# A change to a kernel

A Trainium2 kernel in raw Bass. Each change is traced through the code before it is run; then its result is given, and at the end why.

## The inputs

From the reference program:

~~~python
D_MODEL = 1024
BATCH = 1
SEQ = 512
DEPTH = 1
CHUNK = 64
SSD_HEADS = 8
SSD_HEAD_DIM = 64
SSD_WIDTH = SSD_HEADS * SSD_HEAD_DIM
SSD_GROUPS = 2
SSD_STATE = 128
CONV_WIDTH = 4
XBC_WIDTH = SSD_WIDTH + 2 * SSD_GROUPS * SSD_STATE
HGRN_HEADS = 4
HGRN_HEAD_DIM = 128
HGRN_WIDTH = HGRN_HEADS * HGRN_HEAD_DIM
HGRN_BLOCK = 32
MIX_WIDTH = SSD_WIDTH + HGRN_WIDTH
IN_WIDTH = SSD_WIDTH + XBC_WIDTH + SSD_HEADS + 4 * HGRN_WIDTH
N_EXPERT_GROUPS = 4
EXPERTS_PER_GROUP = 4
N_EXPERTS = N_EXPERT_GROUPS * EXPERTS_PER_GROUP
TOP_K = 2
EXPERT_DIM = 256
EPS = 1e-6
kernel_name = "hymba_ssd_hgrn2_hmoe_trunk"
_drawn_inputs = setup_inputs
def setup_inputs(seed: int = 0) -> dict:
    key = jax.random.key(seed)
    ks = jax.random.split(key, 24)
    f32 = jnp.float32
    nrm = lambda k, shp, sc: jax.random.normal(k, shp, f32) * sc
    dt0 = jnp.exp(jax.random.uniform(ks[5], (DEPTH, SSD_HEADS), f32, math.log(1e-3), math.log(1e-1)))
    return {
        "x": nrm(ks[0], (BATCH, SEQ, D_MODEL), 1.0),
        "norm_mix_w": 1.0 + nrm(ks[1], (DEPTH, D_MODEL), 0.02),
        "w_in": nrm(ks[2], (DEPTH, D_MODEL, IN_WIDTH), D_MODEL ** -0.5),
        "conv_w": nrm(ks[3], (DEPTH, CONV_WIDTH, XBC_WIDTH), CONV_WIDTH ** -0.5),
        "conv_b": nrm(ks[4], (DEPTH, XBC_WIDTH), 0.02),
        "dt_bias": dt0 + jnp.log(-jnp.expm1(-dt0)),
        "a_log": jnp.log(jax.random.uniform(ks[6], (DEPTH, SSD_HEADS), f32, 1.0, 16.0)),
        "d_skip": 1.0 + nrm(ks[7], (DEPTH, SSD_HEADS), 0.1),
        "ssd_norm_w": 1.0 + nrm(ks[8], (DEPTH, SSD_WIDTH), 0.02),
        "hgrn_lb_logits": nrm(ks[9], (DEPTH, HGRN_WIDTH), 0.1),
        "hgrn_norm_w": 1.0 + nrm(ks[10], (DEPTH, HGRN_WIDTH), 0.02),
        "w_out": nrm(ks[11], (DEPTH, MIX_WIDTH, D_MODEL), MIX_WIDTH ** -0.5),
        "norm_ffn_w": 1.0 + nrm(ks[12], (DEPTH, D_MODEL), 0.02),
        "router_group": nrm(ks[13], (DEPTH, D_MODEL, N_EXPERT_GROUPS), D_MODEL ** -0.5),
        "router_expert": nrm(ks[14], (DEPTH, D_MODEL, N_EXPERTS), D_MODEL ** -0.5),
        "w_gate": nrm(ks[15], (DEPTH, N_EXPERTS, D_MODEL, EXPERT_DIM), D_MODEL ** -0.5),
        "w_up": nrm(ks[16], (DEPTH, N_EXPERTS, D_MODEL, EXPERT_DIM), D_MODEL ** -0.5),
        "w_down": nrm(ks[17], (DEPTH, N_EXPERTS, EXPERT_DIM, D_MODEL), EXPERT_DIM ** -0.5),
        "final_norm_w": 1.0 + nrm(ks[18], (D_MODEL,), 0.02),
    }
def setup_inputs(seed=0):
    import zlib
    import numpy as np
    out = dict(_drawn_inputs(seed))
    spreads = {}
    factors = {'ssd_norm_w': 3.103, 'hgrn_norm_w': 3.097, 'norm_ffn_w': 2.897, 'final_norm_w': 2.906}
    for name, (base, spread) in spreads.items():
        noise = np.random.default_rng([zlib.crc32(name.encode()), seed]).standard_normal(out[name].shape)
        drawn = base * np.exp(spread * noise) if base else spread * noise
        out[name] = __import__('jax').numpy.asarray(drawn.astype(out[name].dtype))
    for name, factor in factors.items():
        out[name] = (out[name] * factor).astype(out[name].dtype)
    return out
~~~

## The kernel

This version passes the check below. Parts that the changes do not touch are left out, as marked.

~~~python
from contextlib import ExitStack
import concourse.bass as bass
from concourse import mybir
ALU = mybir.AluOpType
ACT = mybir.ActivationFunctionType
AX_X = mybir.AxisListType.X
F32 = mybir.dt.float32
F32R = mybir.dt.float32r
BF16 = mybir.dt.bfloat16
F16 = mybir.dt.float16
I32 = mybir.dt.int32
U32 = mybir.dt.uint32
P = 128
UNIT = 2048
# ... lines 15 to 17 left out
NO_SLOT = 2048
# ... lines 19 to 21 left out
        self.eng, self.sem, self.n = eng, sem, 0
# ... lines 23 to 26 left out
    def link(self, ins):
        self.mark(ins)
        self.eng.wait_ge(self.sem, self.n)
    def sync(self, n=None):
        self.eng.wait_ge(self.sem, self.n if n is None else n)
def trunk(nc, x, norm_mix_w, w_units, w_dt, conv_w, conv_b, dt_bias, a_log, d_skip, ssd_norm_w, hgrn_lb_logits,
          hgrn_norm_w, norm_ffn_w, router_group, router_expert, w_gate_up, w_down, final_norm_w, out):
    _, T, D = x.shape
    TT = T // P
    KD = D // P
# ... lines 37 to 42 left out
    HH = HW // P
# ... lines 44 to 47 left out
    G = router_group.shape[2]
    NE = w_gate_up.shape[0]
# ... lines 50 to 52 left out
    UC = UNIT // KD
# ... lines 54 to 57 left out
    first = {"f": cf, "q": cq, "i": ci, "g": cg, "z": cz, "x": cx}
# ... lines 59 to 61 left out
    n_in = len(units)
    units += [("o", j * UC) for j in range(D // UC)]
    n_front = len(units)
# ... lines 65 to 89 left out
             ("unit", (U["g"][1], (1,))), ("ssd_out", 3), ("hg_norm", 0), ("gate", 3)]
    order = [(what, (n, (0, 1)) if what == "unit" and isinstance(n, int) else n) for what, n in order]
# ... lines 92 to 97 stand in the diff
        def sem(name):
            return ctx.enter_context(nc.semaphore(name))
        raw = sb("raw", [P, RAW, UNIT])
        wh = sb("wh", [P, SPL, UNIT], F32R)
        wl = sb("wl", [P, SPL, UNIT], F32R)
# ... lines 103 to 105 left out
        X = sb("X", [P, TT, D])
        arena = sb("arena", [P, 23552])
        ident = sb("ident", [P, P])
# ... lines 109 to 131 left out
        def part(n):
            a = ofs[0]
            ofs[0] += n
            return arena[:, a:a + n]
# ... lines 136 to 152 left out
        S = part(W)
# ... lines 154 to 161 left out
        sz = X[:, :, 0:SW]
        xres = arena[:, TT * D:2 * TT * D].rearrange("p (t n) -> p t n", t=TT)
        ofs[0] = 0
        raw_a = [raw[:, 0, :], raw[:, 1, :]]
        raw_b = [raw[:, 2, :], part(UNIT)]
# ... lines 167 to 195 stand in the diff
        assert ofs[0] <= 23552
        wch, wcl = acth[:, 0:UNIT], actl[:, 0:UNIT]
        gth = [acth[:, UNIT + b * D:UNIT + (b + 1) * D] for b in range(2)]
        gtl = [actl[:, UNIT + b * D:UNIT + (b + 1) * D] for b in range(2)]
        bank = [ctx.enter_context(nc.psum_tensor(f"bank{i}", [P, 512], F32)) for i in range(8)]
# ... lines 201 to 208 left out
        dve_step = sem("dve_step")
# ... lines 210 to 219 left out
        wl_ok = sem("wl_ok")
# ... lines 221 to 281 left out
        e2_in = sem("e2_in")
        e2_ok = sem("e2_ok")
# ... lines 284 to 293 stand in the diff
        wha_ok = sem("wha_ok")
        whb_ok = sem("whb_ok")
        whc_ok = sem("whc_ok")
        wla_ok = sem("wla_ok")
        wlb_ok = sem("wlb_ok")
        wlc_ok = sem("wlc_ok")
# ... lines 300 to 305 left out
        hl_ok = sem("hl_ok")
        dn = sem("dn")
# ... lines 308 to 333 stand in the diff
        def split_by(eng, u):
            if u < SPL:
                eng.wait_ge(wlp_ok, u + 1)
            else:
                eng.wait_ge(wl_ok, u - SPL + 1)
        block = ctx.enter_context(nc.Block())
        @block.sync
        def _(sp):
            for tt in range(TT):
                sp.dma_start(X[:, tt, :], x[0, tt * P:(tt + 1) * P, :]).then_inc(x_in[tt], 16)
                if tt == 1:
                    sp.dma_start(bc[:, :], norm_mix_w[0:1, :].broadcast_to([P, D])).then_inc(bc_in, 16)
            sp.dma_start(dtw[:, :], w_dt).then_inc(dtw_in, 16)
            sp.dma_start(raw[:, 0, :], front_src(0)).then_inc(raw_in[0], 16)
# ... lines 348 to 355 left out
            ):
                sp.dma_start(dst, src).then_inc(const_in, 16)
                n += 1
            assert n == CONSTS
            for u in range(1, n_front):
                if u == RAW:
                    sp.wait_ge(h_ok, TT)
                    sp.dma_start(bc[:, 0:SW], ssd_norm_w[0:1, :].broadcast_to([P, SW])).then_inc(mixw_in, 16)
                    sp.dma_start(bc[:, SW:SW + HW], hgrn_norm_w[0:1, :].broadcast_to([P, HW])).then_inc(mixw_in, 16)
                if u >= RAW:
                    split_by(sp, u - RAW)
                sp.dma_start(raw[:, u % RAW, :], front_src(u)).then_inc(raw_in[u % RAW], 16)
            sp.wait_ge(hg_ev, TT)
            sp.dma_start(xres, x[0].rearrange("(t p) n -> p t n", p=P)).then_inc(xres_in, 16)
            sp.wait_ge(yg_ok, TT)
# ... lines 371 to 402 stand in the diff
                        .then_inc(pair_in[tt][c], 16)
            for tt in range(TT):
                sp.wait_ge(fin_ok, tt + 1)
                sp.dma_start(out[0, tt * P:(tt + 1) * P, :], xres[:, tt, :]).then_inc(out_st, 16)
            sp.wait_ge(out_st, 16 * TT)
        @block.gpsimd
        def _(pool):
            ch = Chain(pool, pool_step)
            gp = nc.gpsimd
            gp.memset(eps[:, 0:1], EPS)
            gp.memset(eps[:, 1:2], 4 * EPS).then_inc(eps_ok, 1)
# ... lines 414 to 434 left out
            gp.memset(reset[:, 1, :].rearrange("p (n c) -> p n c", c=P)[:, :, 0:1], 0.0).then_inc(const_ok, 1)
            pool.wait_ge(dtw_h, 1)
            gp.tensor_tensor(dtwl[:, :], dtw[:, :], dtwh[:, :].bitcast(F32), ALU.subtract).then_inc(dtw_l, 1)
            for u in range(SPL):
                pool.wait_ge(wh_ok, u + 1)
                gp.tensor_tensor(wl[:, u % SPL, :], raw[:, u % RAW, :], wh[:, u % SPL, :].bitcast(F32),
                                 ALU.subtract).then_inc(wlp_ok, 1)
            for n in range(2):
                pool.wait_ge(mixw_in, 32)
                pool.wait_ge(ev_dve, evacuated(unit_end[U["g"][n]] - 1)[1])
                c = slice(n * UC, (n + 1) * UC)
                gp.tensor_tensor(sg[:, :, c], sg[:, :, c],
# ... lines 447 to 512 stand in the diff
                pool.wait_ge(whb_ok, h + 1)
# ... lines 514 to 521 stand in the diff
            return ap.rearrange("p (m s c) -> p m s c", s=2, c=BLK)
        @block.scalar
        def _(act):
# ... lines 525 to 527 left out
            def round_unit(u):
                act.wait_ge(raw_in[u % RAW], 16 * (u // RAW + 1))
                if u >= SPL:
                    act.wait_ge(grp, unit_end[u - SPL])
                sc.activation(wh[:, u % SPL, :], raw[:, u % RAW, :], ACT.Copy).then_inc(wh_ok, 1)
            def root(dst, sums, scale, e=0):
                return sc.activation(dst, sums, ACT.Sqrt, scale=scale, bias=eps[:, e:e + 1])
            def round_turned(done, tt):
                for i in (2 * tt, 2 * tt + 1):
                    act.wait_ge(tr_ok, done + i + 1)
                    half = i % 2
                    dst = acth[:, :].rearrange("p (k t) -> p k t", k=KD)[:, 4 * half:4 * half + 4, tt * P:(tt + 1) * P]
                    sc.activation(dst, bank[i][:, :].rearrange("p (k t) -> p k t", k=4), ACT.Copy).then_inc(ah_ok, 1)
# ... lines 541 to 557 left out
            for what, n in order:
# ... lines 559 to 628 left out
                elif what == "hg_scores":
# ... lines 630 to 632 left out
                    dst = sct[:, i % 2, :].rearrange("p (h t) -> p h t", h=HH)
                    src = bank[4][:, :].rearrange("p (h t) -> p h t", h=HH)
# ... lines 635 to 644 left out
                elif what == "conv_t":
                    j = n
                    act.wait_ge(cv_t, j + 1)
                    src = bank[7 if j % 2 else 2][:, :].rearrange("p (t n) -> p t n", t=TT)
                    dst = xs[:, :, j * P:(j + 1) * P] if j < 4 else btok[:, :, (j - 4) * P:(j - 3) * P]
# ... lines 650 to 671 left out
            def turned_half(tt):
                act.wait_ge(h2_tr, 2 * tt + 2)
                act.wait_ge(lg_t, tt - 1)
                sc.activation(h2t[:, tt % 2, 512:1024], bank[3 + 2 * (tt % 2)][:, :], ACT.Copy).then_inc(h2_evb, 1)
            def store_normed(tt):
                act.wait_ge(h2_ok, tt + 1)
                act.dma_start(h2_dram[tt * P:(tt + 1) * P, :], X[:, tt, :]).then_inc(h2_st, 16)
            for t in range(0, TT, 2):
# ... lines 680 to 683 left out
                root(st[:, 5, t:t + 2], st[:, 0, t:t + 2], 1.0 / D).then_inc(std_ok, 1)
# ... lines 685 to 688 left out
            turned_half(2)
# ... lines 690 to 711 stand in the diff
            sc.activation(r1[:, 4], r1[:, 3], ACT.Exp).then_inc(e2_ok, 1)
            ch.link(sc.activation(dec[:, 0, 0:1], ident[:, 0:1], ACT.Silu))
            def round_tokens(step, b):
# ... lines 715 to 759 stand in the diff
                ch.link(sc.activation(X[:, tt, :], xres[:, tt, :], ACT.Square, accum_out=st[:, 0, tt:tt + 1]))
                root(st[:, 5, tt:tt + 1], st[:, 0, tt:tt + 1], 1.0 / D).then_inc(fsd_ok, 1)
        @block.vector
        def _(dve):
            ve = nc.vector
            ch = Chain(dve, dve_step)
            def rest_turned(done, tt):
                for i in (2 * tt, 2 * tt + 1):
                    dve.wait_ge(ah_ok, done + i + 1)
                    half = i % 2
                    ks = slice(4 * half, 4 * half + 4)
                    dst = actl[:, :].rearrange("p (k t) -> p k t", k=KD)[:, ks, tt * P:(tt + 1) * P]
                    hi = acth[:, :].rearrange("p (k t) -> p k t", k=KD)[:, ks, tt * P:(tt + 1) * P].bitcast(F32)
                    ve.tensor_tensor(dst, bank[i][:, :].rearrange("p (k t) -> p k t", k=4), hi,
                                     ALU.subtract).then_inc(al_ok, 1)
            def split_unit(u):
                dve.wait_ge(wh_ok, u + 1)
                ve.tensor_tensor(wl[:, u % SPL, :], raw[:, u % RAW, :], wh[:, u % SPL, :].bitcast(F32),
                                 ALU.subtract).then_inc(wl_ok, 1)
# ... lines 779 to 797 left out
            for what, n in order:
                if what == "unit":
# ... lines 800 to 804 left out
                    for j in parts:
                        src = bank[g % 2]
# ... lines 807 to 829 left out
                        elif kind in "gz":
# ... lines 831 to 833 left out
                            dst = (sg if kind == "g" else sz)[:, t2, c0:c0 + UC]
# ... lines 835 to 1072 left out
            ve.tensor_tensor(r4[:, 0], lgg, r1[:, 0].unsqueeze(2).broadcast_to([P, TT, G]),
                             ALU.subtract).then_inc(ge_in, 1)
            pick = r16[:, 0].rearrange("p t (g j) -> p t g j", g=G)
            ch.link(ve.tensor_tensor(pick, lge, ghot.unsqueeze(3).broadcast_to([P, TT, G, EG]), ALU.mult))
            ch.link(ve.tensor_reduce(ing, pick.rearrange("p t g j -> p t j g"), AX_X, ALU.add))
            first_max(ing, r1[:, 1], hot1, r4[:, 2], r4[:, 3], r1[:, 5])
            ch.link(ve.scalar_tensor_tensor(rest, hot1, NEG, ing, ALU.mult, ALU.add))
# ... lines 1080 to 1173 stand in the diff
            ch.link(ve.tensor_scalar(r1[:, 7], r1[:, 4], 1.0, None, ALU.add))
            ch.link(ve.tensor_tensor(r1[:, 7], r1[:, 7], r1[:, 6], ALU.mult))
# ... lines 1176 to 1197 left out
        def _(pe):
            te = nc.tensor
# ... lines 1200 to 1264 left out
            for what, n in order:
# ... lines 1266 to 1326 left out
                elif what == "conv_t":
                    j = n
                    pe.wait_ge(cv_ok, j + 1)
                    src = conv_at(j)
# ... lines 1331 to 1422 left out
            for tt in range(TT + 1):
                dst = bank[6][:, tt * NE:(tt + 1) * NE]
                for t2 in range(tt):
                    ins = te.matmul(dst, onesb, mb[:, t2, :], start=(t2 == 0), stop=(tt == TT and t2 == TT - 1))
                if tt < TT:
# ... lines 1428 to 1446 stand in the diff
                uh = wh[:, slot, :].rearrange("p (k n) -> p k n", k=kh)
                ul = wl[:, slot, :].rearrange("p (k n) -> p k n", k=kh)
                for k in ks:
                    kt = slot * kh + k
# ... lines 1451 to 1455 left out
            def gate_up_a1(step, b):
                pe.wait_ge(gl_ok, step * 2 + 4)
                pe.wait_ge(hid_ok, step)
                pe.wait_ge(wla_ok, step * 2 + 1)
                gate_up(b, 0, (0, 1), True, False)
# ... lines 1461 to 1473 stand in the diff
                    gate_up_a1(step + 1, o)
                pe.wait_ge(hid_ok, step + 2)
                pe.wait_ge(hl_ok, step + 1)
                for k in range(2):
                    ins = te.transpose(bank[4][:, k * P:(k + 1) * P], hid[:, k * P:(k + 1) * P], ident[:, :])
                ins.then_inc(hid_tr, 1)
                if ahead1:
                    gate_up_a2(step + 1, o)
                pe.wait_ge(hl_ok, step + 2)
                pe.wait_ge(wlc_ok, step * 2 + 2)
                c3h = wch.rearrange("p (k n) -> p k n", k=2)
                c3l = wcl.rearrange("p (k n) -> p k n", k=2)
                for h in range(2):
                    pe.wait_ge(y0_ok if h == 0 else y1_ok, step + 1)
                    terms = []
                    for k in range(2):
                        c, n = slice(k * P, (k + 1) * P), slice(h * 512, (h + 1) * 512)
# ... lines 1491 to 1513 stand in the diff
def kernel(**inputs):
    import numpy as np
# ... lines 1516 to 1529 left out
    down = sent["w_down"][0]
# ... lines 1531 to 1542 left out
~~~

## The check

Each version is built for the chip and then run in the instruction-level simulator with its race detector on. The run must end, and the outputs must be finite and agree with the reference within bounds. A version can fail by a data race, a semaphore race, a deadlock, NaN or inf, wrong values, a read of memory that it has not written, or a refusal by the build. The simulator fills memory that was never written with NaN and refuses most reads of bytes that still belong to an earlier tile.

## Change 1, to the kernel above

~~~diff
--- before.py
+++ after.py
@@ -92,6 +92,9 @@
     CONSTS = 6
     RAW = 3
     SPL = 2
+    WSETS = 3
+    HGB = 4
+    YB = 4
     with ExitStack() as ctx:
         def sb(name, shape, dt=F32):
             return ctx.enter_context(nc.sbuf_tensor(name, shape, dt))
@@ -167,29 +170,31 @@
         raw_c = [part(UNIT)]
         ofs[0] = 2 * TT * D
         raw_c += [part(UNIT)]
-        hg = part(2 * D).rearrange("p (b n) -> p b n", b=2)
-        ysb = part(2 * D).rearrange("p (b n) -> p b n", b=2)
+        raw_a += [part(UNIT)]
+        raw_b += [part(UNIT)]
+        raw_c += [part(UNIT)]
+        hg = [X[:, j, :] for j in range(HGB)]
         h2t = part(2 * D).rearrange("p (b n) -> p b n", b=2)
-        onehot = part(TT * P // 2).bitcast(F16).rearrange("p (t s) -> p t s", t=TT)
-        vals = part(TT * NE).bitcast(F16).rearrange("p (t e c) -> p t e c", t=TT, c=2)
-        vale = part(TT).bitcast(F16).rearrange("p (t c) -> p t c", t=TT)
+        ysb = [h2t[:, 0, :], h2t[:, 1, :], part(D), part(D)]
+        onehot = part(2 * TT * P // 2).bitcast(F16).rearrange("p (c t s) -> p c t s", c=2, t=TT)
+        vals = part(2 * TT * NE).bitcast(F16).rearrange("p (c t i e) -> p c t i e", c=2, t=TT, i=2)
         sil = part(FE)
         hid = part(FE)
         iota1 = part(P)
         iotai = part(P).bitcast(I32)
-        tokc = part(TT)
+        tokc = part(2 * TT).rearrange("p (t i) -> p t i", i=2)
         prio = part(EG)
         lg = part(TT * (G + NE)).rearrange("p (t n) -> p t n", t=TT)
         lgf = h2t[0:G + NE, 0, 0:T]
         r4 = part(12 * TT * 4).rearrange("p (i t n) -> p i t n", i=12, t=TT)
         r1 = part(12 * TT).rearrange("p (i t) -> p i t", i=12)
-        r16 = part(5 * TT * NE).rearrange("p (i t n) -> p i t n", i=5, t=TT)
+        r16 = part(6 * TT * NE).rearrange("p (i t n) -> p i t n", i=6, t=TT)
+        slot = part(2 * TT).rearrange("p (c t) -> p c t", c=2)
         mb = part(TT * NE // 2).bitcast(BF16).rearrange("p (t n) -> p t n", t=TT)
         before = part(P // 2).bitcast(BF16)
         onesb = part(P // 2).bitcast(BF16)
-        gix = part(2).bitcast(I32)
+        gix = part(NE).bitcast(I32)
         six = part(NE).bitcast(I32)
-        sixe = part(2).bitcast(I32)
         rnd = part(4)
         rounds = part(1).bitcast(I32)
         pairs = [arena[:, a:a + 2 * D].rearrange("p (c n) -> p c n", c=2) for a in (0, 2 * D, 8 * D, 10 * D)]
@@ -284,10 +289,9 @@
         m_ok = sem("m_ok")
         pos_mm = sem("pos_mm")
         routed = sem("routed")
-        y_free = sem("y_free")
-        q_ok = sem("q_ok")
-        ix_mm = sem("ix_mm")
-        ix_ok = sem("ix_ok")
+        tab_q = sem("tab_q")
+        tab_mm = sem("tab_mm")
+        tab_ok = sem("tab_ok")
         g_tr = sem("g_tr")
         gh_ok = sem("gh_ok")
         gl_ok = sem("gl_ok")
@@ -308,26 +312,33 @@
         y0_ok = sem("y0_ok")
         y1_ok = sem("y1_ok")
         next_ok = sem("next_ok")
-        six_ok = sem("six_ok")
         pool_tick = sem("pool_tick")
         res_ok = sem("res_ok")
         fsd_ok = sem("fsd_ok")
         fin_ok = sem("fin_ok")
-        ra_in, rb_in, rc_in, gat_in, sca_out = ([sem(f"{n}{b}") for b in range(2)]
-                                                for n in ("ra_in", "rb_in", "rc_in", "gat_in", "sca_out"))
+        ra_in, rb_in, rc_in = ([sem(f"{n}{b}") for b in range(WSETS)] for n in ("ra_in", "rb_in", "rc_in"))
+        gat_in = [sem(f"gat_in{j}") for j in range(HGB)]
+        sca_out = [sem(f"sca_out{j}") for j in range(YB)]
         pair_in = [[sem(f"pair_in{t}_{c}") for c in range(2)] for t in range(TT)]
         h2_dram = nc.dram_tensor("h2_dram", (T, D), F32, kind="Internal").ap()
         pairs_dram = nc.dram_tensor("pairs_dram", (2 * T, D), F32, kind="Internal").ap()
         AHEAD_DVE = ((gl_ok, 2), (hl_ok, 1), (hid_ok, 1), (y1_ok, 1))
-        PAIRS = NE // 2
         CAP = 112
         MOST = (T + CAP - 1) // CAP
-        def expert_rounds(eng, body):
+        IN_SET = [(NE - w + WSETS - 1) // WSETS for w in range(WSETS)]
+        PER_Y = NE // YB
+        def later_rounds(eng, body):
             eng.wait_ge(routed, 1)
             n = eng.value_load(rounds[0:1, 0:1], min_val=1, max_val=MOST)
-            with eng.Fori(0, n) as r:
-                body(r, r * NE)
+            with eng.If(n > 1):
+                with eng.Fori(1, n) as r:
+                    body(r, r * NE)
             return n
+        def set_uses(r, e):
+            return r * IN_SET[e % WSETS] + e // WSETS + 1
+        def y_free(eng, r, e, first_round):
+            if e >= YB or not first_round:
+                eng.wait_ge(sca_out[e % YB], (r * PER_Y + e // YB) * 16)
         def front_src(u):
             kind, c = units[u]
             return w_units[((co if kind == "o" else 0) + c) // UC]
@@ -371,32 +382,43 @@
             sp.dma_start(bc[:, :], norm_ffn_w[0:1, :].broadcast_to([P, D])).then_inc(bc2_in, 16)
             sp.dma_start(rt[:, :, 0:G], router_group[0].rearrange("(k p) n -> p k n", p=P)).then_inc(rt_in, 16)
             sp.dma_start(rt[:, :, G:G + NE], router_expert[0].rearrange("(k p) n -> p k n", p=P)).then_inc(rt_in, 16)
-            def load_expert(e, b, step):
-                for h, (dst, into, split) in enumerate(((raw_a[b], ra_in[b], wla_ok), (raw_b[b], rb_in[b], wlb_ok))):
-                    if step is not None:
-                        sp.wait_ge(split, (step - 1) * 2)
-                    src = w_gate_up[bass.ds(e, 1), h, :, :].rearrange("o p n -> p (o n)")
-                    sp.dma_start(dst, src).then_inc(into, 16)
-                if step is not None:
-                    sp.wait_ge(wlc_ok, (step - 1) * 2)
-                sp.dma_start(raw_c[b], w_down[bass.ds(e, 1), :, :].rearrange("o p n -> p (o n)")).then_inc(rc_in[b], 16)
-            sp.wait_ge(wl_ok, n_front - SPL)
-            load_expert(0, 0, None)
-            load_expert(1, 1, None)
-            with sp.Fori(1, PAIRS) as pp:
-                for b in range(2):
-                    load_expert(pp * 2 + b, b, pp * 2 + b)
+            def load_a(e):
+                sp.dma_start(raw_a[e % WSETS], w_gate_up[e, 0]).then_inc(ra_in[e % WSETS], 16)
+            def load_b(e):
+                sp.dma_start(raw_b[e % WSETS], w_gate_up[e, 1]).then_inc(rb_in[e % WSETS], 16)
+            def load_c(e):
+                sp.dma_start(raw_c[e % WSETS], w_down[e]).then_inc(rc_in[e % WSETS], 16)
+            def sp_round(r, base, first_round=False):
+                for e in range(WSETS if first_round else 0, NE + 1):
+                    held = base + e - WSETS + 1 if e >= WSETS else base
+                    if e < NE:
+                        sp.wait_ge(wla_ok, held * 2)
+                        load_a(e)
+                    if e - 1 >= (WSETS if first_round else 0):
+                        before_c = base + e - WSETS if e > WSETS else base
+                        sp.wait_ge(wlc_ok, before_c * 2)
+                        load_c(e - 1)
+                    if e < NE:
+                        sp.wait_ge(wlb_ok, held * 2)
+                        load_b(e)
+            load_c(0)
+            split_by(sp, n_in + 1)
+            load_a(0)
+            load_b(1)
+            load_c(1)
+            split_by(sp, n_in + 2)
+            load_a(1)
+            load_a(2)
+            split_by(sp, n_in + 3)
+            load_b(0)
+            load_b(2)
+            load_c(2)
+            sp_round(0, 0, True)
             sp.wait_ge(h2_ok, TT)
             sp.dma_start(bc[:, :], final_norm_w[None, :].broadcast_to([P, D])).then_inc(bc3_in, 16)
-            sp.wait_ge(routed, 1)
-            n = sp.value_load(rounds[0:1, 0:1], min_val=1, max_val=MOST)
-            with sp.If(n > 1):
-                with sp.Fori(1, n) as r:
-                    with sp.Fori(0, PAIRS) as pp:
-                        for b in range(2):
-                            load_expert(pp * 2 + b, b, r * NE + pp * 2 + b)
-            for b in range(2):
-                sp.wait_ge(sca_out[b], n * (16 * PAIRS))
+            n = later_rounds(sp, sp_round)
+            for j in range(YB):
+                sp.wait_ge(sca_out[j], n * (16 * PER_Y))
             for tt in range(TT):
                 for c in range(2):
                     sp.dma_start(pairs[tt][:, c, :], pairs_dram[c * T + tt * P:c * T + (tt + 1) * P, :])\
@@ -447,66 +469,60 @@
                                  bc[:, SW + n * UC:SW + (n + 1) * UC].unsqueeze(1).broadcast_to([P, TT, UC]),
                                  ALU.mult).then_inc(gw_ok, 1)
             pool.wait_ge(yg_ok, TT)
-            gp.memset(hg[:, :, :], 0.0)
             gp.memset(onesb, 1.0)
             gp.memset(before, 1.0)
             for i in range(EG):
                 gp.memset(prio[:, i:i + 1], float(EG - i))
             ch.link(gp.iota(iotai, [[1, P]], base=1, channel_multiplier=0))
             ch.link(gp.tensor_copy(iota1, iotai))
-            ch.link(gp.iota(iotai[:, 0:TT], [[P, TT]], base=-NO_SLOT, channel_multiplier=1))
-            gp.tensor_copy(tokc, iotai[:, 0:TT])
+            ch.link(gp.iota(iotai[:, 0:2 * TT].rearrange("p (t i) -> p t i", i=2), [[P, TT], [T, 2]], base=-NO_SLOT,
+                            channel_multiplier=1))
+            gp.tensor_copy(tokc, iotai[:, 0:2 * TT].rearrange("p (t i) -> p t i", i=2))
             gp.affine_select(out=before, in_=before, compare_op=ALU.is_ge, fill=0.0, base=-1, pattern=[[1, P]],
                              channel_multiplier=-1).then_inc(moe_mem, 1)
-            def gather(step, b, first=False):
-                pool.wait_ge(ix_ok, step + 1)
+            def gather(base, e, first_round):
+                j = e % HGB
+                if e >= HGB:
+                    pool.wait_ge(g_tr, (base + e - HGB + 1) * 2)
+                elif first_round:
+                    pool.wait_ge(tab_ok, 1)
+                else:
+                    pool.wait_ge(g_tr, base * 2)
                 pool.sem_inc(pool_tick, 1)
-                gp.indirect_dma_start(hg[0:CAP, b, :], None, h2_dram,
-                                      bass.IndirectOffsetOnAxis(ap=gix[0:CAP, b:b + 1], axis=0),
-                                      bounds_check=T - 1, oob_is_err=False).then_inc(gat_in[b], 16)
-            def split_a(step, b):
+                gp.indirect_dma_start(hg[j][0:CAP, :], None, h2_dram,
+                                      bass.IndirectOffsetOnAxis(ap=gix[0:CAP, e:e + 1], axis=0),
+                                      bounds_check=T - 1, oob_is_err=False).then_inc(gat_in[j], 16)
+            def split_a(step, e):
+                b = e % WSETS
                 for h in range(2):
                     c = slice(h * UNIT // 2, (h + 1) * UNIT // 2)
                     pool.wait_ge(wha_ok, step * 2 + (h + 1))
                     gp.tensor_tensor(wl[:, 0, c], raw_a[b][:, c], wh[:, 0, c].bitcast(F32),
                                      ALU.subtract).then_inc(wla_ok, 1)
-            def scatter(e, step, b):
-                pool.wait_ge(y0_ok, step + 2)
-                pool.wait_ge(y1_ok, step + 2)
+            def scatter(r, base, e):
+                j = e % YB
+                pool.wait_ge(y0_ok, base + e + 2)
+                pool.wait_ge(y1_ok, base + e + 2)
+                if e == 0:
+                    pool.wait_ge(tab_ok, r * 2 + 2)
                 pool.sem_inc(pool_tick, 1)
-                gp.tensor_copy(sixe[:, b:b + 1], six[:, bass.ds(e, 1)]).then_inc(six_ok, 1)
-                pool.wait_ge(six_ok, step + 1)
-                pool.sem_inc(pool_tick, 1)
-                gp.indirect_dma_start(pairs_dram, bass.IndirectOffsetOnAxis(ap=sixe[0:CAP, b:b + 1], axis=0),
-                                      ysb[0:CAP, b, :], None, bounds_check=2 * T - 1, oob_is_err=False)\
-                    .then_inc(sca_out[b], 16)
-            def outputs_stored(b, uses):
-                pool.wait_ge(sca_out[b], uses * 16)
-                pool.sem_inc(y_free, 1)
-            def pool_expert(e, step, b, uses_other, ahead2, ahead3):
-                if ahead2:
-                    split_a(step + 2, b)
-                if ahead3:
-                    gather(step + 3, 1 - b)
-                if uses_other is not None:
-                    outputs_stored(1 - b, uses_other)
-                scatter(e, step, b)
-            def pool_round(r, base):
-                gather(base, 0)
-                gather(base + 1, 1)
-                with pool.If(r > 0):
+                gp.indirect_dma_start(pairs_dram, bass.IndirectOffsetOnAxis(ap=six[0:CAP, e:e + 1], axis=0),
+                                      ysb[j][0:CAP, :], None, bounds_check=2 * T - 1, oob_is_err=False)\
+                    .then_inc(sca_out[j], 16)
+            def pool_round(r, base, first_round=False):
+                if not first_round:
+                    pool.wait_ge(tab_ok, r * 2 + 1)
+                for e in range(HGB):
+                    gather(base, e, first_round)
+                if not first_round:
                     split_a(base, 0)
                 split_a(base + 1, 1)
-                gather(base + 2, 0)
-                used = r * PAIRS
-                pool_expert(0, base, 0, None, True, True)
-                pool_expert(1, base + 1, 1, used + 1, True, True)
-                with pool.Fori(1, PAIRS - 2) as pp:
-                    for b in range(2):
-                        pool_expert(pp * 2 + b, base + pp * 2 + b, b, used + pp + b, True, True)
-                for e in range(NE - 4, NE):
-                    pool_expert(e, base + e, e % 2, used + (e + 1) // 2, e + 2 < NE, e + 3 < NE)
-                outputs_stored((NE - 1) % 2, used + PAIRS)
+                for e in range(NE):
+                    if e + 2 < NE:
+                        split_a(base + e + 2, e + 2)
+                    if e + HGB < NE:
+                        gather(base, e + HGB, first_round)
+                    scatter(r, base, e)
             split_a(0, 0)
             for h in range(2):
                 c = slice(h * UNIT // 2, (h + 1) * UNIT // 2)
@@ -514,8 +530,8 @@
                 gp.tensor_tensor(wl[:, 1, c], raw_b[0][:, c], wh[:, 1, c].bitcast(F32),
                                  ALU.subtract).then_inc(wlb_ok, 1)
             pool.wait_ge(h2_st, 16 * TT)
-            pool.sem_inc(y_free, 2)
-            expert_rounds(pool, pool_round)
+            pool_round(0, 0, True)
+            later_rounds(pool, pool_round)
         def conv_at(jj):
             return cvx[:, jj % 2, :] if jj < 4 else bct[:, jj - 4, :]
         def h4(ap):
@@ -690,22 +706,22 @@
             turned_half(3)
             def halves(which):
                 return [slice(h * UNIT // 2, (h + 1) * UNIT // 2) for h in which]
-            def round_a(step, b, uses):
-                act.wait_ge(ra_in[b], uses * 16)
+            def round_a(r, e):
+                act.wait_ge(ra_in[e % WSETS], set_uses(r, e) * 16)
                 for c in halves((0, 1)):
-                    sc.activation(wh[:, 0, c], raw_a[b][:, c], ACT.Copy).then_inc(wha_ok, 1)
-            def round_b(step, b, uses, which=(0, 1)):
-                act.wait_ge(rb_in[b], uses * 16)
+                    sc.activation(wh[:, 0, c], raw_a[e % WSETS][:, c], ACT.Copy).then_inc(wha_ok, 1)
+            def round_b(r, e, which=(0, 1)):
+                act.wait_ge(rb_in[e % WSETS], set_uses(r, e) * 16)
                 for c in halves(which):
-                    sc.activation(wh[:, 1, c], raw_b[b][:, c], ACT.Copy).then_inc(whb_ok, 1)
-            def round_c(step, b, uses):
-                act.wait_ge(dn, step * 2 + 2)
-                act.wait_ge(rc_in[b], uses * 16)
+                    sc.activation(wh[:, 1, c], raw_b[e % WSETS][:, c], ACT.Copy).then_inc(whb_ok, 1)
+            def round_c(r, base, e):
+                act.wait_ge(dn, (base + e) * 2 + 2)
+                act.wait_ge(rc_in[e % WSETS], set_uses(r, e) * 16)
                 for c in halves((0, 1)):
-                    sc.activation(wch[:, c], raw_c[b][:, c], ACT.Copy).then_inc(whc_ok, 1)
-            round_a(0, 0, 1)
-            round_b(0, 0, 1)
-            round_c(0, 0, 1)
+                    sc.activation(wch[:, c], raw_c[e % WSETS][:, c], ACT.Copy).then_inc(whc_ok, 1)
+            round_a(0, 0)
+            round_b(0, 0)
+            round_c(0, 0, 0)
             act.wait_ge(ge_in, 1)
             sc.activation(r4[:, 1], r4[:, 0], ACT.Exp).then_inc(ge_ok, 1)
             act.wait_ge(e2_in, 1)
@@ -715,45 +731,39 @@
                 for h in range(2):
                     act.wait_ge(g_tr, step * 2 + (h + 1))
                     sc.activation(gth[b][:, h * 512:(h + 1) * 512], bank[2 + h][:, :], ACT.Copy).then_inc(gh_ok, 1)
-            def act_expert(e, step, b, uses, ahead1, ahead2, down=True):
-                o = 1 - b
-                uses1 = uses + b
-                if ahead1:
-                    round_tokens(step + 1, o)
-                if down:
-                    round_c(step, b, uses)
+            def act_expert(r, base, e, first_round):
+                step, b = base + e, e % 2
+                if e + 1 < NE:
+                    round_tokens(step + 1, 1 - b)
+                if e:
+                    round_c(r, base, e)
                 act.wait_ge(gu_b, step + 1)
                 sc.activation(sil, bank[b][:, 0:FE], ACT.Silu).then_inc(sil_ok, 1)
-                if ahead1:
-                    round_b(step + 1, o, uses1, (0,))
+                if e + 1 < NE:
+                    round_b(r, e + 1, (0,))
                 act.wait_ge(hid_tr, step + 1)
                 sc.activation(hidh[:, :], bank[4][:, 0:FE], ACT.Copy).then_inc(hh_ok, 1)
-                if ahead1:
-                    round_b(step + 1, o, uses1, (1,))
-                if ahead2:
+                if e + 1 < NE:
+                    round_b(r, e + 1, (1,))
+                if e + 2 < NE:
                     act.wait_ge(gu_a, step + 2)
-                    round_a(step + 2, b, uses + 1)
+                    round_a(r, e + 2)
                 act.wait_ge(dn, step * 2 + 3)
-                act.wait_ge(y_free, step + 1)
-                sc.activation(ysb[:, b, 0:512], bank[5][:, :], ACT.Copy).then_inc(y0_ok, 1)
-            def act_round(r, base):
-                used = r * PAIRS
-                with act.If(r > 0):
-                    round_a(base, 0, used + 1)
-                    round_b(base, 0, used + 1)
-                    round_c(base, 0, used + 1)
+                y_free(act, r, e, first_round)
+                sc.activation(ysb[e % YB][:, 0:512], bank[5][:, :], ACT.Copy).then_inc(y0_ok, 1)
+            def act_round(r, base, first_round=False):
+                if not first_round:
+                    round_a(r, 0)
+                    round_b(r, 0)
+                    round_c(r, base, 0)
                 round_tokens(base, 0)
                 act.wait_ge(gu_a, base + 1)
-                round_a(base + 1, 1, used + 1)
-                act_expert(0, base, 0, used + 1, True, True, down=False)
-                act_expert(1, base + 1, 1, used + 1, True, True)
-                with act.Fori(1, PAIRS - 1) as pp:
-                    for b in range(2):
-                        act_expert(pp * 2 + b, base + pp * 2 + b, b, used + pp + 1, True, True)
-                act_expert(NE - 2, base + NE - 2, 0, used + PAIRS, True, False)
-                act_expert(NE - 1, base + NE - 1, 1, used + PAIRS, False, False)
+                round_a(r, 1)
+                for e in range(NE):
+                    act_expert(r, base, e, first_round)
             act.sem_inc(y0_ok, 1)
-            expert_rounds(act, act_round)
+            act_round(0, 0, True)
+            later_rounds(act, act_round)
             ch.link(sc.activation(dec[:, 0, 0:1], ident[:, 0:1], ACT.Sqrt))
             for tt in range(TT):
                 act.wait_ge(res_ok, tt + 1)
@@ -1080,94 +1090,93 @@
             first_max(rest, r1[:, 2], hot2, r4[:, 2], r4[:, 3], r1[:, 5])
             ve.tensor_tensor(r1[:, 3], r1[:, 2], r1[:, 1], ALU.subtract).then_inc(e2_in, 1)
             for n, hot in ((1, hot1), (2, hot2)):
-                ve.tensor_tensor(r16[:, n].rearrange("p t (g j) -> p t g j", g=G),
+                ins = ve.tensor_tensor(r16[:, n].rearrange("p t (g j) -> p t g j", g=G),
                                  ghot.unsqueeze(3).broadcast_to([P, TT, G, EG]),
                                  hot.unsqueeze(2).broadcast_to([P, TT, G, EG]), ALU.mult)
-            ch.link(ve.tensor_copy(vals[:, :, :, 0], tokc.unsqueeze(2).broadcast_to([P, TT, NE])))
+            ch.link(ins)
             ch.link(ve.tensor_tensor(r16[:, 3], r16[:, 1], r16[:, 2], ALU.add))
             ve.tensor_copy(mb, r16[:, 3]).then_inc(m_ok, 1)
-            ve.scalar_tensor_tensor(vals[:, :, :, 1], r16[:, 2], float(T), tokc.unsqueeze(2).broadcast_to([P, TT, NE]),
-                                    ALU.mult, ALU.add)
+            ve.tensor_tensor(vals[:, 0], r16[:, 1].unsqueeze(2).broadcast_to([P, TT, 2, NE]),
+                             tokc[:, :, 0:1].unsqueeze(3).broadcast_to([P, TT, 2, NE]), ALU.mult)
+            ve.tensor_tensor(vals[:, 1], r16[:, 2].unsqueeze(2).broadcast_to([P, TT, 2, NE]),
+                             tokc.unsqueeze(3).broadcast_to([P, TT, 2, NE]), ALU.mult)
             dve.wait_ge(pos_mm, 1)
             pos = bank[6][:, 0:TT * NE].rearrange("p (t e) -> p t e", t=TT)
-            ve.scalar_tensor_tensor(r16[:, 4], pos, 1.0, r16[:, 3], ALU.add, ALU.mult)
+            for c in range(2):
+                ins = ve.scalar_tensor_tensor(r16[:, 4 + c], pos, 1.0, r16[:, 1 + c], ALU.add, ALU.mult)
+            ch.link(ins)
+            ch.link(ve.tensor_reduce(slot, r16[:, 4:6], AX_X, ALU.add))
+            def find_all():
+                for c in range(2):
+                    ve.tensor_tensor(onehot[:, c], iota1.unsqueeze(1).broadcast_to([P, TT, P]),
+                                     slot[:, c].unsqueeze(2).broadcast_to([P, TT, P]),
+                                     ALU.is_equal).then_inc(tab_q, 1)
+            def tables(r):
+                dve.wait_ge(tab_mm, r + 1)
+                ve.tensor_scalar(gix, bank[7][:, 0:NE], float(NO_SLOT), None, ALU.add).then_inc(tab_ok, 1)
+                ve.tensor_scalar(six, bank[7][:, NE:2 * NE], float(NO_SLOT), None, ALU.add).then_inc(tab_ok, 1)
+            find_all()
             ch.link(ve.tensor_reduce(rnd[:, 0:1], bank[6][:, TT * NE:TT * NE + NE], AX_X, ALU.max))
             ch.link(ve.tensor_scalar(rnd[:, 1:2], rnd[:, 0:1], float(CAP), 1.0, ALU.is_gt, ALU.add))
+            tables(0)
             for k in range(2, MOST):
                 ch.link(ve.scalar_tensor_tensor(rnd[:, 1:2], rnd[:, 0:1], float(k * CAP), rnd[:, 1:2], ALU.is_gt,
                                                 ALU.add))
             ve.tensor_copy(rounds, rnd[:, 1:2]).then_inc(routed, 1)
-            def slots(e, step):
-                ve.tensor_copy(vale, vals[:, :, bass.ds(e, 1), :].rearrange("p t o c -> p t (o c)"))
-                ve.tensor_tensor(onehot, iota1.unsqueeze(1).broadcast_to([P, TT, P]),
-                                 r16[:, 4][:, :, bass.ds(e, 1)].broadcast_to([P, TT, P]),
-                                 ALU.is_equal).then_inc(q_ok, 1)
-            def indices(e, step, b):
-                dve.wait_ge(ix_mm, step + 1)
-                ve.tensor_scalar(gix[:, b:b + 1], bank[7][:, 0:1], float(NO_SLOT), None, ALU.add)
-                ve.tensor_scalar(six[:, bass.ds(e, 1)], bank[7][:, 1:2], float(NO_SLOT), None,
-                                 ALU.add).then_inc(ix_ok, 1)
             def rest_tokens(step, b):
                 for h in range(2):
                     c = slice(h * 512, (h + 1) * 512)
                     dve.wait_ge(gh_ok, step * 2 + (h + 1))
                     ve.tensor_tensor(gtl[b][:, c], bank[2 + h][:, :], gth[b][:, c].bitcast(F32),
                                      ALU.subtract).then_inc(gl_ok, 1)
-            def split_b(step, b):
+            def split_b(step, e):
+                b = e % WSETS
                 for h in range(2):
                     c = slice(h * UNIT // 2, (h + 1) * UNIT // 2)
                     dve.wait_ge(whb_ok, step * 2 + (h + 1))
                     ve.tensor_tensor(wl[:, 1, c], raw_b[b][:, c], wh[:, 1, c].bitcast(F32),
                                      ALU.subtract).then_inc(wlb_ok, 1)
-            def split_c(step, b, h):
+            def split_c(step, e, h):
                 c = slice(h * UNIT // 2, (h + 1) * UNIT // 2)
                 dve.wait_ge(whc_ok, step * 2 + (h + 1))
-                ve.tensor_tensor(wcl[:, c], raw_c[b][:, c], wch[:, c].bitcast(F32), ALU.subtract).then_inc(wlc_ok, 1)
-            def dve_expert(e, step, b, uses, ahead1, ahead2, ahead3, down=True):
-                o = 1 - b
-                if ahead1:
-                    rest_tokens(step + 1, o)
-                if ahead2:
-                    indices(e + 2, step + 2, b)
-                if down:
-                    split_c(step, b, 0)
+                ve.tensor_tensor(wcl[:, c], raw_c[e % WSETS][:, c], wch[:, c].bitcast(F32),
+                                 ALU.subtract).then_inc(wlc_ok, 1)
+            def dve_expert(r, base, e, first_round):
+                step, b = base + e, e % 2
+                if e + 1 < NE:
+                    rest_tokens(step + 1, 1 - b)
+                if e:
+                    split_c(step, e, 0)
                 dve.wait_ge(sil_ok, step + 1)
                 ve.tensor_tensor(hid, bank[b][:, FE:2 * FE], sil, ALU.mult).then_inc(hid_ok, 1)
-                if down:
-                    split_c(step, b, 1)
+                if e:
+                    split_c(step, e, 1)
                 dve.wait_ge(hh_ok, step + 1)
                 ve.tensor_tensor(hidl[:, :], bank[4][:, 0:FE], hidh[:, :].bitcast(F32), ALU.subtract).then_inc(hl_ok, 1)
-                if ahead1:
-                    split_b(step + 1, o)
-                if ahead3:
-                    slots(e + 3, step + 3)
+                if e + 1 < NE:
+                    split_b(step + 1, e + 1)
                 dve.wait_ge(dn, step * 2 + 4)
-                dve.wait_ge(y_free, step + 1)
-                ve.tensor_copy(ysb[:, b, 512:1024], bank[6][:, :]).then_inc(y1_ok, 1)
-            def dve_round(r, base):
-                used = r * PAIRS
-                slots(0, base)
-                indices(0, base, 0)
-                slots(1, base + 1)
-                indices(1, base + 1, 1)
-                slots(2, base + 2)
+                y_free(dve, r, e, first_round)
+                ve.tensor_copy(ysb[e % YB][:, 512:1024], bank[6][:, :]).then_inc(y1_ok, 1)
+            def dve_round(r, base, first_round=False):
+                if not first_round:
+                    for j in range(YB):
+                        dve.wait_ge(sca_out[j], r * (16 * PER_Y))
+                    ve.tensor_scalar(iota1, iota1, float(CAP), None, ALU.add).then_inc(next_ok, 1)
+                    dve.wait_ge(next_ok, r)
+                    find_all()
+                    tables(r)
                 split_c(base, 0, 0)
                 split_c(base, 0, 1)
-                with dve.If(r > 0):
+                if not first_round:
                     split_b(base, 0)
                 rest_tokens(base, 0)
-                dve_expert(0, base, 0, used + 1, True, True, True, down=False)
-                dve_expert(1, base + 1, 1, used + 1, True, True, True)
-                with dve.Fori(1, PAIRS - 2) as pp:
-                    for b in range(2):
-                        dve_expert(pp * 2 + b, base + pp * 2 + b, b, used + pp + 1, True, True, True)
-                for e in range(NE - 4, NE):
-                    dve_expert(e, base + e, e % 2, used + e // 2 + 1, e + 1 < NE, e + 2 < NE, e + 3 < NE)
-                ve.tensor_scalar(iota1, iota1, float(CAP), None, ALU.add).then_inc(next_ok, 1)
-                dve.wait_ge(next_ok, r + 1)
+                for e in range(NE):
+                    dve_expert(r, base, e, first_round)
             for freed, n in AHEAD_DVE:
                 dve.sem_inc(freed, n)
-            expert_rounds(dve, dve_round)
+            dve_round(0, 0, True)
+            later_rounds(dve, dve_round)
             dve.wait_ge(ge_ok, 1)
             ch.link(ve.tensor_reduce(r1[:, 6], r4[:, 1], AX_X, ALU.add))
             dve.wait_ge(e2_ok, 1)
@@ -1428,19 +1437,22 @@
                     te.matmul(dst, before, mb[:, tt, :], start=(tt == 0), stop=True)
             ins.then_inc(pos_mm, 1)
             keep_warm(10)
-            def find_tokens(step):
-                pe.wait_ge(q_ok, step + 1)
-                for tt in range(TT):
-                    ins = te.matmul(bank[7][:, 0:2], onehot[:, tt, :], vale[:, tt, :], start=(tt == 0),
-                                    stop=(tt == TT - 1))
-                ins.then_inc(ix_mm, 1)
-            def turn_tokens(step, b, uses):
-                pe.wait_ge(gat_in[b], uses * 16)
+            def find_all(r):
+                for c in range(2):
+                    pe.wait_ge(tab_q, r * 2 + c + 1)
+                    for tt in range(TT):
+                        ins = te.matmul(bank[7][:, 0:2 * NE], onehot[:, c, tt, :],
+                                        vals[:, c, tt].rearrange("p i e -> p (i e)"),
+                                        start=(c == 0 and tt == 0), stop=(c == 1 and tt == TT - 1))
+                ins.then_inc(tab_mm, 1)
+            def turn_tokens(r, base, e):
+                step, j = base + e, e % HGB
+                pe.wait_ge(gat_in[j], (r * (NE // HGB) + e // HGB + 1) * 16)
                 pe.wait_ge(gl_ok, step * 2 + 2)
                 for half in range(2):
                     for k in range(4):
                         ins = te.transpose(bank[2 + half][:, k * P:(k + 1) * P],
-                                           hg[:, b, (4 * half + k) * P:(4 * half + k + 1) * P], ident[:, :])
+                                           hg[j][:, (4 * half + k) * P:(4 * half + k + 1) * P], ident[:, :])
                     ins.then_inc(g_tr, 1)
             def gate_up(b, slot, ks, first, last):
                 kh = KD // 2
@@ -1461,13 +1473,12 @@
             def gate_up_a2(step, b):
                 pe.wait_ge(wla_ok, step * 2 + 2)
                 gate_up(b, 0, (2, 3), False, False).then_inc(gu_a, 1)
-            def pe_expert(e, step, b, uses, ahead1, ahead2):
+            def pe_expert(r, base, e):
+                step, b = base + e, e % 2
                 o = 1 - b
+                ahead1 = e + 1 < NE
                 if ahead1:
-                    turn_tokens(step + 1, o, uses + b)
-                if ahead2:
-                    pe.wait_ge(ix_ok, step + 2)
-                    find_tokens(step + 2)
+                    turn_tokens(r, base, e + 1)
                 pe.wait_ge(wlb_ok, step * 2 + 2)
                 gate_up(b, 1, range(4), False, True).then_inc(gu_b, 1)
                 if ahead1:
@@ -1491,23 +1502,18 @@
                         terms += [(hidh[:, c], c3h[:, k, n]), (hidh[:, c], c3l[:, k, n]), (hidl[:, c], c3h[:, k, n])]
                     products(bank[5 + h][:, :], terms).then_inc(dn, 1)
             def pe_round(r, base):
-                used = r * PAIRS
-                find_tokens(base)
-                pe.wait_ge(ix_ok, base + 1)
-                find_tokens(base + 1)
+                find_all(r)
                 keep_warm(14)
-                turn_tokens(base, 0, used + 1)
+                turn_tokens(r, base, 0)
                 keep_warm(4)
                 pe.wait_ge(gl_ok, base * 2 + 4)
                 pe.wait_ge(wla_ok, base * 2 + 1)
                 gate_up(0, 0, (0, 1), True, False)
                 gate_up_a2(base, 0)
-                with pe.Fori(0, PAIRS - 1) as pp:
-                    for b in range(2):
-                        pe_expert(pp * 2 + b, base + pp * 2 + b, b, used + pp + 1, True, True)
-                pe_expert(NE - 2, base + NE - 2, 0, used + PAIRS, True, False)
-                pe_expert(NE - 1, base + NE - 1, 1, used + PAIRS, False, False)
-            expert_rounds(pe, pe_round)
+                for e in range(NE):
+                    pe_expert(r, base, e)
+            pe_round(0, 0)
+            later_rounds(pe, pe_round)
 _SENT = ["x", "norm_mix_w", "w_units", "w_dt", "conv_w", "conv_b", "dt_bias", "a_log", "d_skip", "ssd_norm_w",
          "hgrn_lb_logits", "hgrn_norm_w", "norm_ffn_w", "router_group", "router_expert", "w_gate_up", "w_down",
          "final_norm_w"]
~~~

### Trace

1. Hunks in order.
 - Constants WSETS=3, HGB=4, YB=4.
 - Arena: third raw_a/raw_b/raw_c sets; hg becomes the four slices of X; ysb takes h2t plus two parts; onehot, vals and tokc double; r16 gets 6 planes; slot added; gix and six are NE wide; vale and sixe go.
 - Semaphores: y_free, q_ok, ix_mm, ix_ok and six_ok go; tab_q, tab_mm, tab_ok come; ra/rb/rc_in have three each, gat_in and sca_out four each.
 - Helpers later_rounds, set_uses, y_free.
 - SP: earlier first loads, unrolled rounds. Pool: no hg memset, new gather/scatter. ACT: unrolled. DVE: one table per round. PE: find_all into bank[7][:, 0:32].

2. Arena sum in 4-byte columns. raw_b[1] 0–2048, raw_c[0] 2048–4096, xres 4096–8192, raw_c[1] 8192–10240, raw_a[2] to 12288, raw_b[2] to 14336, raw_c[2] to 16384, h2t to 18432, ysb[2..3] to 20480, onehot (2·4·128/2=512) to 20992, vals (128) to 21120, sil and hid to 21632, iota1 and iotai to 21888, tokc 21896, prio 21900, lg 21980, r4 22172, r1 22220, r16 (384) 22604, slot 22612, mb, before, onesb 22772, gix and six 22804, rnd and rounds 22809. The assert allows 23552. The `pairs` slices cover 0–4096 and 8192–12288, all raw sets, loaded after every sca_out wait. Fits.

3. Do the first loads overwrite raw slots still in use? UC=256, so 3584/256 gives n_in=14 and n_front=18. Output units 14..17 use raw slots 2,0,1,2. `split_by(sp, n_in + 1)` precedes load_a(0) into slot 0 (last user 15); n_in+2 precedes load_a(1) into slot 1 (last user 16); n_in+3 precedes load_b(0) into slot 2 (last user 17). Each split follows ACT's rounding, so both readers are finished. Closed.

4. Are the arena targets dead that early? load_c(0) waits only on `sp.wait_ge(yg_ok, TT)`, and load_b(1), load_c(1) on one split more. Pool's memsets, which also wait on yg_ok alone, move up to columns 21632–22772. What the front phase keeps there is in left-out lines 136 to 161. The printed `sz = X[:, :, 0:SW]` puts the SSD gate in X, outside the arena. No printed line reads those columns after yg_ok. Undecided, with no fault shown.

5. hg is X now, and the memset is gone. Transposes read all 128 partitions of hg[j], while gather writes rows 0..111 and skips out-of-bounds rows. Does unwritten memory appear? `act.dma_start(h2_dram[...], X[:, tt, :])` shows each X slice holding the full normed activations, so stale rows are finite. Those table entries are 2048 and the scatter drops them. For the overwrite, Pool waits `h2_st, 16 * TT`, then tab_ok 1, which comes from DVE after the logits were formed. X is written again only in the final Square, after res_ok. Closed.

6. ysb[0], ysb[1] alias h2t and lgf. ACT's first write there waits on dn of expert 0; PE runs matmuls in program order, so its h2t and lgf reads are long done. DVE's half likewise follows dn. Closed.

7. Table values. tokc[p,t,i] = −2048 + 128t + 512i + p, from −2048 to −1025, exact in fp16. vals[:,0] uses i=0 for both halves; vals[:,1] uses both. slot sums (pos+1)·r16 over experts, leaving one number per token and choice. onehot matches iota1. bank[7] columns 0..15 give token−2048, 16..31 give token + c·512 − 2048; adding 2048 recovers the index, and an empty cell gives 2048, beyond both bounds. Rows 112..127 are never gathered, and later rounds add 112 to iota1. Correct.

8. find_all flags: start only at c=0, tt=0, so first_mm clears bank 7 once and the other seven matmuls add. DVE reads after `tab_mm, r + 1`. Does keep_warm(14) collide with that read? Its body is left out; the earlier code likewise ran it beside a DVE read of bank 7, and its hunk leaves it alone. The reduce of bank[6] is linked before `dve.sem_inc(freed, n)` releases y1_ok, which gates PE's bank 6 write. Closed as far as printed.

9. DVE read-after-write: the two r16 products link on the last one, the queue is strict FIFO, and slot is linked before find_all. vals is read only by PE, after tab_q from later DVE instructions. tokc is written on Pool before the affine_select that raises moe_mem; both copies work on each core's own partitions. DVE's wait on it is left out.

10. Load counts. Expert e takes set e%3. IN_SET = (18//3, 17//3, 16//3) = (6,5,5), matching 0,3,..15; 1,..13; 2,..14. First trip e=3: wla_ok ≥ 2, step 0 split. Middle e=8: wla_ok ≥ 12, steps 0..5, set 2's last user being 5. load_c(7) waits wlc_ok ≥ 10, steps 0..4, last user 4. Last e=16: only load_c(15), wlc_ok ≥ 26, steps 0..12, last user 12. set_uses(0,8)=3: uses 2,5,8. Each of these semaphores has one load in flight, as the Trainium skill's DMA page advises.

11. Gather and scatter. Gather e=4 waits g_tr ≥ 2 (expert 0 turned); e=15 waits g_tr ≥ 24, experts 0..11, last user of buffer 3 being 11. PE waits gat_in (e//4+1)·16. y_free for e=5 waits sca_out[1] ≥ 16, expert 1 stored; e=15 waits 48. Scatter waits y0_ok and y1_ok ≥ e+2, one being the initial credit. e=0 also waits tab_ok 2, covering six. Closed.

12. Is there a cycle? Pool's split_a(e+2) and gather(e+4) come before scatter(e). split_a(2) needs ACT's round_a inside expert 0, after gu_a 2; PE's gate_up_a of step 1 needs the split issued earlier. ACT waits on y only for expert e−4. SP at trip e waits on splits of e−3 or e−4, ahead of consumption. DVE's tables(0) needs only PE's find_all(0). No cycle.

13. Later rounds. DVE waits all sca_out ≥ r·64, then next_ok ≥ r, before rebuilding onehot, gix and six; every gather and scatter reading them has ended. PE waits tab_q r·2+1 and +2. Pool waits tab_ok r·2+1, gathers on g_tr ≥ base·2. SP's e=0..2 wait all splits of the previous round. No count is off.

14. Operand rules: the matmul is fp16 with 32 output columns. vals, onehot and slot use at most three free dims. gix and six are int32 from one PSUM input. GpSimd touches no PSUM. Net five more semaphores; the total is not formable from the print.

15. Every printed count and ordering closes. The riskiest new access is the gather into X; `pool.wait_ge(h2_st, 16 * TT)` with `pool.wait_ge(tab_ok, 1)` closes it. The remaining doubt is the earlier arena use of step 4, which hidden lines decide. The forecast is a pass, with a data race there as the likeliest alternative.

Verdict before the run: it passes the check (chance of passing: 71 in 100).

### Result

The version passed the check. It also gave the right result on a Trainium2 chip.

## Why change 1 passed

A near version failed with a data race:

~~~text
RaceCondition: Single-core race (core 0)
READ(arena) without proper synchronization with prior op WRITE(arena) which is DVE instruction #325, but this READ is only synchronized with DVE instructions through #323.
Prior Instruction I-2999 : DVE TensorTensor out=[dt.float32@arena_set+22284:[[23552, 128], [1, 64]]] in=[dt.float32@arena_set+22044:[[23552, 128], [1, 16], [0, 4]], dt.float32@arena_set+22060:[[23552, 128], [4, 4], [0, 4], [1, 4]]] op=AluOpType.mult 
[cut]
~~~

From that version to this one:

~~~diff
--- before.py
+++ after.py
@@ -1091,7 +1091,8 @@
             ve.tensor_tensor(r1[:, 3], r1[:, 2], r1[:, 1], ALU.subtract).then_inc(e2_in, 1)
             for n, hot in ((1, hot1), (2, hot2)):
-                ve.tensor_tensor(r16[:, n].rearrange("p t (g j) -> p t g j", g=G),
+                ins = ve.tensor_tensor(r16[:, n].rearrange("p t (g j) -> p t g j", g=G),
                                  ghot.unsqueeze(3).broadcast_to([P, TT, G, EG]),
                                  hot.unsqueeze(2).broadcast_to([P, TT, G, EG]), ALU.mult)
+            ch.link(ins)
             ch.link(ve.tensor_tensor(r16[:, 3], r16[:, 1], r16[:, 2], ALU.add))
             ve.tensor_copy(mb, r16[:, 3]).then_inc(m_ok, 1)
~~~

It could most easily have broken where DVE reads back the two `r16` products. The change deletes `ch.link(ve.tensor_copy(vals[:, :, :, 0], ...))`, whose wait stood between those products and the add into `r16[:, 3]`. The new `ch.link(ins)` puts a wait back there, on the second product. DVE is a strict FIFO, so its completion covers the first product too.

The near version lacks exactly that line. Its message names a write at column 22284 with 64 elements. `r16` starts at 22220, so this is plane 1, the product with `hot1`. The read was ordered only through #323, while the write is #325. The reader is cut off; it is likely `ve.tensor_tensor(r16[:, 3], r16[:, 1], r16[:, 2], ALU.add)`, the next DVE instruction that reads plane 1.

The deciding rule is that queue order does not make a same-engine read-after-write safe without a wait. It comes from the Trainium skill's VectorE page, and the message agrees with it. This version passed in the simulator and also gave the right result on the chip; the near version on a chip is not run.

The trace in hindsight. The forecast was right. Step 9 decided it: "the two r16 products link on the last one". It did not note that the link replaces the wait lost with the deleted `vals` copy, and step 15 named the gather into X as riskiest instead.

Step 4 is false in "waits only on `sp.wait_ge(yg_ok, TT)`": the same SP queue has already passed `sp.wait_ge(hg_ev, TT)` and `split_by` up to unit 14. Likewise "on yg_ok alone": Pool has also passed `mixw_in` and `ev_dve`.

Steps 4 and 8 rested on left-out lines: the arena's front-phase tenants and `keep_warm`'s body. The pass settles both for the runs made. The other counts, recomputed, hold.

To carry over. When a change deletes an instruction that carried a wait on its own engine, check that every later VectorE read of the results before it still has a wait in front, since queue order alone does not make them visible.
